# A change to a kernel

A Trainium2 kernel in Tile. Each change is traced through the code before it is run; then its result is given, and at the end why.

## The inputs

From the reference program:

~~~python
D_MODEL = 2048
BATCH = 1
SEQ = 512
DEPTH = 1
HEAD_DIM = 64
N_HEADS_SWA = 16
N_KV_SWA = 4
N_HEADS_SB = 16
WINDOW = 128
BLOCK = 128
MEM_LEN = 256
N_HEADS_MEM = 4
HEAD_DIM_MEM = D_MODEL // N_HEADS_MEM
D_SWA = N_HEADS_SWA * HEAD_DIM
D_KV_SWA = N_KV_SWA * HEAD_DIM
D_SB = N_HEADS_SB * HEAD_DIM
D_MIX = D_SWA + D_SB
D_IN = D_SWA + 2 * D_KV_SWA + 3 * D_SB
D_FF = -(-8 * D_MODEL // (3 * 256)) * 256
ALPHA = (2.0 * DEPTH) ** 0.25
BETA = (8.0 * DEPTH) ** -0.25
LN_EPS = 1e-5
RMS_EPS = 1e-6
kernel_name = "hymba_swa_sink_stickbreak_deepnorm_layer"
_first_inputs = setup_inputs
_narrow_inputs = setup_inputs
~~~

The reference program's inputs, by name, type and shape:

~~~text
x: float32 [1, 512, 2048]
mem: float32 [1, 256, 2048]
w_in: float32 [1, 2048, 4608]
sinks: float32 [1, 16]
g_swa: float32 [1, 1024]
g_sb: float32 [1, 1024]
w_o: float32 [1, 2048, 2048]
ln1_g: float32 [1, 2048]
ln1_b: float32 [1, 2048]
w_q_mem: float32 [1, 2048, 2048]
w_kv_mem: float32 [1, 2048, 4096]
w_o_mem: float32 [1, 2048, 2048]
ln2_g: float32 [1, 2048]
ln2_b: float32 [1, 2048]
w_gate_up: float32 [1, 2048, 11264]
w_down: float32 [1, 5632, 2048]
ln3_g: float32 [1, 2048]
ln3_b: float32 [1, 2048]
~~~

## The kernel

This version passes the check below. Parts that the changes do not touch are left out, as marked.

~~~python
from contextlib import ExitStack
import numpy as np
import concourse.bass as bass
import concourse.tile as tile
from concourse import mybir
from concourse._compat import with_exitstack
F32 = mybir.dt.float32
F32R = mybir.dt.float32r
AF = mybir.ActivationFunctionType
ALU = mybir.AluOpType
AX = mybir.AxisListType
P = 128
S = 512
D = 2048
NCH = D // P
NT = S // P
M = 256
FF = 5632
NFT = FF // P
ALPHA = 2.0 ** 0.25
# ... lines 21 to 33 stand in the diff
@with_exitstack
def layer(ctx, tc, io, out):
    nc = tc.nc
    ctx.enter_context(nc.allow_non_contiguous_dma(reason="layout"))
    ctx.enter_context(tc.manual_schedule(engines={mybir.EngineType.PE, mybir.EngineType.SP}))
    PS = bass.MemoryType.PSUM
# ... lines 40 to 50 stand in the diff
    def mtile(shape, name, dt=F32R):
        return pm.tile(shape, dt, tag="m", name=name)
    def ttile(role, shape, name, dt=F32):
# ... lines 54 to 61 stand in the diff
        return ps.tile([P, 2, 512], F32, tag="z", name=name, bufs=2)
    def ps_lin(name):
        return ps.tile([P, 512], F32, tag="lin", name=name, bufs=2)
    def ps_tr(name):
        return ps.tile([P, 512], F32, tag="tr", name=name)
    def ps_av(name):
        return ps.tile([P, 512], F32, tag="av", name=name)
    def four_banks(i, name):
        if i % 2 == 0:
            a, b = ps_z(f"{name}a"), ps_z(f"{name}b")
            return [a[:, 0], b[:, 0], a[:, 1], b[:, 1]]
        return [ps_lin(f"{name}a"), ps_lin(f"{name}b"), ps_tr(f"{name}c"), ps_av(f"{name}d")]
    def split(hi, lo, src):
        nc.scalar.copy(hi, src)
        return nc.vector.tensor_tensor(lo, src, f32(hi), op=ALU.subtract)
    def urgent(f, *args, **kw):
        with tc.high_priority():
            f(*args, **kw)
    def stage(src, name):
        st = pw.tile([P, 1024], F32, tag="ws", name=f"{name}s")
        nc.sync.dma_start(st, src)
        return st
    def unit(src, name):
        st = stage(src, name)
        hi = pw.tile([P, 1024], F32R, tag="wh", name=f"{name}h")
        lo = pw.tile([P, 1024], F32R, tag="wl", name=f"{name}l")
        latest[0] = split(hi, lo, st).ins
        return hi, lo
    latest = [None]
    def mm3(acc, lhs, rhs, first, last):
        lh, ll = lhs
        rh, rl = rhs
        nc.tensor.matmul(acc, lh, rh, start=first, stop=False)
        nc.tensor.matmul(acc, lh, rl, start=False, stop=False)
        nc.tensor.matmul(acc, ll, rh, start=False, stop=last)
# ... lines 97 to 101 left out
    def at(pair, *idx):
        return pair[0][idx], pair[1][idx]
    ALL = slice(None)
    def cs(i, w):
        return slice(i * w, (i + 1) * w)
    nc.scalar.preload_act_table_set("natural_log_exp_and_others")
    ident = const.tile([P, P], F32, name="ident")
# ... lines 109 to 130 left out
    for nb in range(2):
        acc = four_banks(nb, f"v{nb}")
        for u in range(8):
            if nb == 0 and u == 0:
                st, ws = pw.tile([P, 2, 512], F32, tag="ws", name="x0s"), pw.tile([P, 1024], F32, tag="ws", name="wvb0s")
                w = pw.tile([P, 1024], F32R, tag="wh", name="wvb0h"), pw.tile([P, 1024], F32R, tag="wl", name="wvb0l")
# ... lines 137 to 142 left out
            elif nb == 0:
                st = stage(io["xT"][u], f"x{u}").rearrange("p (c n) -> p c n", c=2)
# ... lines 145 to 155 left out
    acc = four_banks(0, "va")
# ... lines 157 to 165 left out
    def project(key, src, scale):
        name = key[0] + str(key[1])
        acc = ps_lin(f"pj{name}")
# ... lines 169 to 174 left out
        hl = gtile([P, 2, 512], name, F32R)
# ... lines 176 to 183 left out
    def load_mem():
        mh = [xtile(0, [P, 8, M], f"mh{i}") for i in range(2)]
        ml = [xtile(0, [P, 8, M], f"ml{i}") for i in range(2)]
        for u in range(4):
            st = stage(io["memT"][u], f"mem{u}").rearrange("p (c n) -> p c n", c=4)
# ... lines 189 to 203 left out
    def mem_values():
        load_mem()
        th = [xtile(1, [P, 8, M], f"mvh{i}") for i in range(2)]
# ... lines 207 to 210 left out
    class Head:
        def __init__(self, i):
            self.i = i
            self.o = None
# ... lines 215 to 242 left out
    class Stick:
        def __init__(self, p, n, head, avs):
            self.p, self.n, self.head, self.avs = p, n, head, avs
            self.needs = [("kb", p), ("qb", p)]
# ... lines 247 to 272 left out
        def parts(self):
            p, n = self.p, self.n
            def turn(kk):
                if kk == 0:
                    self.pth = ttile(2, [P, 1024], f"pbh{p}_{n}", F32R)
                    self.ptl = ttile(3, [P, 1024], f"pbl{p}_{n}", F32R)
                nn = min(2, n + 1 - kk)
                tr = ps_tr(f"trb{p}_{n}_{kk}")
                for i in range(nn):
                    for h in range(2):
                        nc.tensor.transpose(tr[:, cs(2 * i + h, P)], self.a[:, h, cs(kk + i, P)], ident)
                sl = slice(kk * 256, (kk + nn) * 256)
                urgent(split, self.pth[:, sl], self.ptl[:, sl], tr[:, :nn * 256])
# ... lines 286 to 297 left out
    class Window:
        def __init__(self, j, st, head):
            self.j, self.st, self.head = j, st, head
            self.needs = [("ka", j // 4), ("qa", j)]
        def scores(self):
            j, st = self.j, self.st
# ... lines 304 to 310 left out
            s4 = s.rearrange("p h (b n) -> p (h b) n", b=2)
# ... lines 312 to 333 left out
        def parts(self):
            j, st = self.j, self.st
# ... lines 336 to 338 left out
            def turn(b):
                s = self.s
                if b == 0:
                    self.pth = ttile(2, [P, 1024], f"pah{j}_{st}", F32R)
                    self.ptl = ttile(3, [P, 1024], f"pal{j}_{st}", F32R)
                tr = ps_tr(f"tra{j}_{st}_{b}")
                for i in range(len(kts(b))):
                    for h in range(2):
                        nc.tensor.transpose(tr[:, cs(2 * i + h, P)], s[:, h, b * 256 + i * P:b * 256 + (i + 1) * P], ident)
                w = len(kts(b)) * 256
                urgent(split, self.pth[:, b * 512:b * 512 + w], self.ptl[:, b * 512:b * 512 + w], tr[:, :w])
# ... lines 350 to 360 left out
    class Filler:
        def __init__(self):
            self.todo = []
            self.done = 0
        def add(self, gen):
            self.todo.append(gen)
        def run(self, n):
            while n > 0 and self.todo:
                try:
                    next(self.todo[0])
                    n -= 1
                    self.done += 1
                except StopIteration:
                    self.todo.pop(0)
# ... lines 375 to 377 left out
        def drain(self):
            while self.todo:
                self.run(1)
    fill = Filler()
    steps = []
# ... lines 383 to 394 left out
    for key in steps[0].needs:
# ... lines 396 to 398 left out
    for i in range(len(steps) + LAG + 2):
        pieces = steps[i - LAG].parts() if 0 <= i - LAG < len(steps) else []
# ... lines 401 to 406 left out
    for k in range(0, len(plan), 6):
        lo = max(k - 1, 0)
# ... lines 409 to 412 left out
        for i, pieces in enumerate(window, lo):
            for key in (steps[i].needs if i < len(steps) else []) + (steps[i + 1].needs if i + 1 < len(steps) else []):
                fill.until(key)
            for piece in pieces:
                piece()
                n += 1
                fill.run(base + quanta * n // count - fill.done)
    fill.drain()
    kth = [mtile([P, 4, M], f"kth{i}") for i in range(4)]
    ktl = [gtile([P, 4, M], f"ktl{i}", F32R) for i in range(4)]
    def kt(c):
        return kth[c // 4][:, c % 4], ktl[c // 4][:, c % 4]
    mixh = [mtile([P, 2, 512], f"mixh{i}") for i in range(8)]
    mixl = [mtile([P, 2, 512], f"mixl{i}") if i < 2 else ttile((0, 2, 3)[i % 3], [P, 2, 512], f"mixl{i}", F32R)
            for i in range(8)]
    def load_mix(u):
        st = stage(mix_d[u], f"mix{u}").rearrange("p (c n) -> p c n", c=2)
        split(mixh[u], mixl[u], st)
    for i, _ in enumerate(mem_project(io["w_mk"], "mk", kt)):
        if i % 16 == 15:
# ... lines 433 to 442 stand in the diff
                yield io["w_o"][nb, u], f"wo{nb}_{u}"
        for h in range(4):
            for nb in range(4):
                for u in range(2):
                    yield io["w_mo"][nb, h, u], f"wmo{nb}_{h}_{u}"
        for hp in range(2):
            for i2 in range(8):
                for h in (2 * hp, 2 * hp + 1):
                    yield io["w_mq"][h, i2], f"wmq{h}_{i2}"
        for half in range(2):
            for pair in range(2):
# ... lines 454 to 486 stand in the diff
    def ycol(t, nb):
        return y[t][nb // 2][:, cs(nb % 2, 512)]
    def residual(t, nb, acc):
        urgent(nc.vector.scalar_tensor_tensor, ycol(t, nb), ycol(t, nb), ALPHA, acc, op0=ALU.mult, op1=ALU.add)
    stats = {}
    def bn(name, t, nb):
        if (name, t) not in stats:
            stats[name, t] = sm.tile([P, 4, 6], F32, tag="bst", name=f"{name}st{t}", bufs=4)
        nc.vector.bn_stats(stats[name, t][:, nb], ycol(t, nb))
    for nb in range(4):
        acc = four_banks(nb, f"wo{nb}")
        for u in range(8):
            w = next_unit()
            for c in range(2):
                for t in range(NT):
                    k = 2 * u + c
                    lhs = (mixh[u][:, c, cs(t, P)], mixl[u][:, c, cs(t, P)])
                    mm3(acc[t], lhs, at(w, ALL, cs(c, 512)), k == 0, k == 15)
            if nb == 0:
                nc.sync.dma_start(y[u % 4][u // 4], io["x_nat"][u % 4, u // 4])
        for t in range(NT):
            residual(t, nb, acc[t])
            bn("n1", t, nb)
    def load_gb(gname, bname, tile_of=gtile):
        g = [tile_of([P, 1024], f"{gname}{i}", F32) for i in range(2)]
        b = [tile_of([P, 1024], f"{bname}{i}", F32) for i in range(2)]
        for i in range(2):
            nc.sync.dma_start(g[i], io[gname][cs(i, 1024)].partition_broadcast(P))
            nc.sync.dma_start(b[i], io[bname][cs(i, 1024)].partition_broadcast(P))
        return g, b
    def measure(name, ts, nbs):
        for t in ts:
            for nb in nbs:
# ... lines 520 to 526 stand in the diff
        mv = sm.tile([P, 4], F32, tag="mv", name=f"{name}mv{t}", bufs=4)
        nc.vector.bn_aggr(mv[:, 0:2], stats[name, t])
        mu, v, r0, r1 = (mv[:, i:i + 1] for i in range(4))
        nc.vector.tensor_scalar_add(v, v, LN_EPS)
        nc.scalar.activation(r0, v, AF.Ln)
        nc.scalar.activation(r0, r0, AF.Exp, scale=-0.5)
        nc.vector.scalar_tensor_tensor(r1, r0, v, r0, op0=ALU.mult, op1=ALU.mult)
        nc.vector.tensor_scalar(r1, r1, -0.5, 1.5, op0=ALU.mult, op1=ALU.add)
        nc.vector.tensor_tensor(r0, r0, r1, op=ALU.mult)
        return mu, r0
    def normalise(t, mu, r0, gb, shared, to):
        g, b = gb
        if shared:
# ... lines 540 to 546 stand in the diff
                nc.gpsimd.tensor_tensor(yn, yn, gc, op=ALU.mult)
                nc.scalar.mul(yn, yn, r0)
                nc.gpsimd.tensor_tensor(yn, yn, bc, op=ALU.add)
                continue
            nc.vector.scalar_tensor_tensor(yn, yc, mu, gc, op0=ALU.subtract, op1=ALU.mult)
            yield
            nc.vector.scalar_tensor_tensor(yn, yn, r0, bc, op0=ALU.mult, op1=ALU.add)
            yield
    def transposed(name):
        hh, hl = {}, {}
        def put(t, nb, bank):
            if nb not in hh:
                hh[nb] = xtile(nb // 2, [P, 4, 512], f"{name}h{nb}")
                hl[nb] = xtile(nb // 2, [P, 4, 512], f"{name}l{nb}")
            tr = bank(f"{name}tr{t}_{nb}")
            for c in range(4):
                o = (nb % 2) * 512 + c * P
                nc.tensor.transpose(tr[:, cs(c, P)], y[t][nb // 2][:, o:o + P], ident)
            urgent(split, hh[nb][:, :, cs(t, P)], hl[nb][:, :, cs(t, P)], tr.rearrange("p (c n) -> p c n", c=4))
            yield
# ... lines 567 to 570 left out
    def free_bank(name):
        spare.append(spare.pop(0))
        return spare[-1](name)
    class Side(Filler):
        def run(self, n):
            if self.todo:
                with tc.issue_after(latest[0]):
                    super().run(n)
    side = Side()
    gb = load_gb("ln1_g", "ln1_b", mtile)
    put, hc = transposed("h1")
    for t in range(NT):
        to = [mtile([P, 1024], f"y{t}_{i}", F32) if t == 1 else ttile(t, [P, 1024], f"y{t}_{i}") for i in range(2)]
        side.add(layer_norm(t, "n1", gb, to=to))
    for nb in range(2):
# ... lines 586 to 588 left out
        for nb in range(4):
# ... lines 590 to 600 left out
    side.drain()
    for nb in range(2, 4):
# ... lines 603 to 605 left out
    def keys(hp, i2):
        name = f"kq{hp}_{i2}"
        banks = (ps_lin, ps_lin), (ps_tr, ps_av)
        acc = [bank(f"{name}_{i}") for i, bank in enumerate(banks[i2 % 2])]
        spare[:] = banks[1 - i2 % 2]
        kh, kl = mtile([P, 2, 512], f"{name}h"), mtile([P, 2, 512], f"{name}l")
# ... lines 612 to 622 left out
    def soft(hp, t, sc):
        sc = sc.rearrange("p (h m) -> p h m", h=2)
        pr = otile(f"pr{hp}_{t}").rearrange("p (h m) -> p h m", h=2)
        nm = sm.tile([P, 2], F32, tag="nm", name=f"mnm{hp}_{t}")
        rs = sm.tile([P, 2], F32, tag="rs", name=f"mrs{hp}_{t}")
        nc.vector.tensor_reduce(nm, sc, axis=AX.X, op=ALU.max)
# ... lines 629 to 633 left out
        nc.vector.tensor_tensor(pr, pr, rs.unsqueeze(2).to_broadcast([P, 2, M]), op=ALU.mult)
        def turn(tr):
            for i in range(2):
                for m in range(2):
                    nc.tensor.transpose(tr[:, cs(2 * i + m, P)], pr[:, i, cs(m, P)], ident)
            for i in range(2):
                h = 2 * hp + i
                if h not in pth:
                    pth[h], ptl[h] = mtile([P, 2, 512], f"pmh{h}"), mtile([P, 2, 512], f"pml{h}")
                urgent(split, pth[h][:, :, cs(t, P)], ptl[h][:, :, cs(t, P)],
                       tr[:, cs(i, 256)].rearrange("p (m n) -> p m n", m=2))
# ... lines 645 to 652 left out
    for hp in range(2):
        acc = four_banks(0, f"s{hp}")
        for i2 in range(8):
            following = keys(*divmod(8 * hp + i2 + 1, 8)) if (hp, i2) != (1, 7) else None
            if i2 < 7:
                scores(acc, i2, kq, range(NT))
            kq = following if i2 < 7 else kq
            if hp == 1 and i2 in (2, 3, 4, 5):
                turns.pop(0)((ps_lin if i2 % 2 else ps_tr)(f"ptr0_{i2}"))
        last, kq = kq, following
        done = {}
        for ts in ((0, 2), (1, 3)):
            scores(acc, 7, last, ts[:1])
            scores(acc, 7, last, ts[1:])
            done.update((t, soft(hp, t, acc[t])) for t in ts)
        turns += [done[t] for t in range(NT)]
# ... lines 669 to 675 stand in the diff
            spare[:] = [ps_tr, ps_av, ps_lin, ps_lin] if pair == 1 else [ps_z1]
            for h in range(4):
                for j in range(2):
                    nb = 2 * pair + j
                    w = next_unit()
                    if turns and 2 * h + j >= TURN:
                        turns.pop(0)(ps_z1(f"ptr1_{h}_{j}"))
                    for c in range(2):
                        for i in range(2):
                            mm3(acc[2 * i + j], pmem(h, c, 2 * half + i), at(w, ALL, cs(c, 512)),
                                h == 0 and c == 0, h == 3 and c == 1)
                    side.run(SIDE2)
            for i in range(2):
                for j in range(2):
                    t, nb = 2 * half + i, 2 * pair + j
                    residual(t, nb, acc[2 * i + j])
            side.add(measure("n2", (2 * half, 2 * half + 1), (2 * pair, 2 * pair + 1)))
# ... lines 693 to 792 stand in the diff
def _tiles_ws(w):
    k, n = w.shape
    return np.ascontiguousarray(w.reshape(k // 1024, 8, P, n // P, P).transpose(3, 0, 2, 1, 4)).reshape(
        n // P, k // 1024, P, 1024)
def _tiles_as(w):
    k, n = w.shape
    return np.ascontiguousarray(w.reshape(k // 256, 2, P, n // 512, 512).transpose(3, 0, 2, 1, 4)).reshape(
        n // 512, k // 256, P, 1024)
def _arrange(inp):
    a = {k: np.asarray(v) for k, v in inp.items()}
    x, mem = a["x"][0], a["mem"][0]
    w_in = a["w_in"][0]
    order = [a_head(j, half) for j in range(8) for half in range(2)]
    rows = np.concatenate([np.arange(h * 64, h * 64 + 64) for h in order])
    r = {}
# ... lines 808 to 810 left out
    r["w_qa"] = _tiles_ws(w_in[:, :1024][:, rows])
    r["w_ka"] = _tiles_ws(w_in[:, 1024:1280])
    r["w_va"] = np.ascontiguousarray(w_in[:, 1280:1536].reshape(4, 4, P, 256).transpose(0, 2, 1, 3)).reshape(4, P, 1024)
    r["w_qb"] = _tiles_ws(w_in[:, 1536:2560])
    r["w_kb"] = _tiles_ws(w_in[:, 2560:3584])
    r["w_vb"] = _tiles_as(w_in[:, 3584:4608])
    w_o = a["w_o"][0]
    r["w_o"] = _tiles_as(np.concatenate([w_o[:1024][rows], w_o[1024:]], axis=0))
    r["g_mix"] = np.ascontiguousarray(
        np.concatenate([a["g_swa"][0][rows], a["g_sb"][0]]).reshape(16, P).T)
    r["sinks"] = np.ascontiguousarray(a["sinks"][0][order])
    w_kv = a["w_kv_mem"][0]
    r["w_mk"] = _tiles_ws(w_kv[:, :D])
    r["w_mv"] = _tiles_ws(w_kv[:, D:])
    wq = a["w_q_mem"][0].T
# ... lines 826 to 833 stand in the diff
    bd = np.zeros((P, P), np.float32)
    bd[:64, :64] = bd[64:, 64:] = 1.0 / 64
    r["bd"] = bd
    q = np.arange(P)[:, None]
    kk = np.arange(256)[None]
    far = np.float32(1e30)
    d0, d1 = q - kk, q + P - kk
    dm0 = np.where(d0 >= 0, d0, far).astype(np.float32)
    dm1 = np.where((d1 >= 0) & (d1 < P), d1, far).astype(np.float32)
    r["dmt"] = np.ascontiguousarray(np.stack([dm0, dm1], axis=1))
    return r
def kernel(**inputs):
    import concourse.bacc as bacc
    from concourse.bass_utils import run_bass_kernel_spmd
    arrays = _arrange(inputs)
    nc = bacc.Bacc("TRN2", target_bir_lowering=False, num_devices=1)
    io = {k: nc.dram_tensor(f"in_{k}", v.shape, mybir.dt.from_np(v.dtype), kind="ExternalInput").ap()
# ... lines 851 to 856 left out
~~~

## The check

Each version is built for the chip and then run in the instruction-level simulator with its race detector on. The run must end, and the outputs must be finite and agree with the reference within bounds. A version can fail by a data race, a semaphore race, a deadlock, NaN or inf, wrong values, a read of memory that it has not written, or a refusal by the build. The simulator fills memory that was never written with NaN and refuses most reads of bytes that still belong to an earlier tile. Tile gives a tile its slot at its first write; tiles of one tag take their slots in the order in which the code first writes them, while other ready work may be reordered; a deadlock over slots is found when the kernel is built. The race detector takes semaphore waits and drains, with what follows from them, as order. Queue order serves between TensorE's matmuls and transposes, except in the row-tile case below; on another engine it does not order a compute instruction's write after an earlier compute instruction's read, whatever the distance. It also counts as data races, when nothing orders them, two engines on one PSUM bank and 32-partition quadrant, reads included; two matmuls from different row tiles of one tiling mode into one bank and quadrant; and two Pool instructions in which different Q7 cores both read or both write the same 16 partitions, the cores being counted from each operand's start partition. A wait on an engine's compute instruction covers its earlier compute instructions. Most reads of SBUF or PSUM bytes last written under another tensor's name are refused, padding included.

## Change 1, to the kernel above

~~~diff
--- before.py
+++ after.py
@@ -21,13 +21,15 @@
 LN_EPS = 1e-5
 RMS_EPS = 1e-6
 MEM_SCALE = 512.0 ** -0.5
-FF_CHUNKS = [6, 6, 5, 3, 2]
+NB = FF // 512
+DOWN = [8, 8, 6]
+EARLY = 3
+LOADS = 2
 LAG = 2
 SIDE = 2
 SIDE2 = 2
 SIDE3 = 2
 AHEAD = 2
-HALVED = 2
 TURN = 2
 def a_head(j, half):
     return 4 * (2 * (j // 4) + half) + j % 4
@@ -40,11 +42,15 @@
     const = ctx.enter_context(tc.tile_pool(name="const", bufs=1))
     px = ctx.enter_context(tc.tile_pool(name="px", bufs=4))
     pm = ctx.enter_context(tc.tile_pool(name="pm", bufs=14))
+    sm = ctx.enter_context(tc.tile_pool(name="sm", bufs=2))
     pt = ctx.enter_context(tc.tile_pool(name="pt", bufs=2))
     pg = ctx.enter_context(tc.tile_pool(name="pg", bufs=4))
     pw = ctx.enter_context(tc.tile_pool(name="pw", bufs=3))
-    sm = ctx.enter_context(tc.tile_pool(name="sm", bufs=2))
-    ps = ctx.enter_context(tc.tile_pool(name="ps", bufs=1, space=PS))
+    banks = ctx.enter_context(ExitStack())
+    def open_banks(k):
+        banks.close()
+        return banks.enter_context(tc.tile_pool(name=f"ps{k}", bufs=1, space=PS, reuse_waits="tile"))
+    ps = open_banks(0)
     dram = ctx.enter_context(tc.tile_pool(name="dram", bufs=1, space=bass.MemoryType.DRAM))
     def xtile(half, shape, name, dt=F32R):
         return px.tile(shape, dt, tag=f"x{half}", name=name)
@@ -54,8 +60,8 @@
         return pt.tile(shape, dt, tag=f"t{role}", name=name)
     def gtile(shape, name, dt=F32):
         return pg.tile(shape, dt, tag="g", name=name)
-    def otile(name):
-        return sm.tile([P, 512], F32, tag="o", name=name, bufs=4)
+    def otile(name, dt=F32):
+        return sm.tile([P, 512], dt, tag="o", name=name, bufs=4)
     def f32(ap):
         return ap.bitcast(F32)
     def ps_z(name):
@@ -433,10 +439,6 @@
             load_mix(i // 16)
     vt = mem["v"]
     vo_d = dram.tile([4, 4, P, 1024], F32, name="vo_d")
-    chunks, at0 = [], 0
-    for n in FF_CHUNKS:
-        chunks.append(list(range(at0, at0 + n)))
-        at0 += n
     def coming():
         for nb in range(4):
             for u in range(8):
@@ -454,33 +456,100 @@
                 for h in range(4):
                     for nb in (2 * pair, 2 * pair + 1):
                         yield vo_d[nb, h], f"wvo{half}_{nb}_{h}"
-        def glu_units(prs, name):
-            for pr in prs:
-                for f in (2 * pr, 2 * pr + 1):
-                    for gu in range(2):
-                        for u in range(2):
-                            yield io["w_gu"][f, gu, u], f"wgu{name}{f}_{gu}_{u}"
-        def down_units(prs):
-            for nb in range(4):
-                for pr in prs:
-                    yield io["w_dn"][pr, nb], f"wdn{pr}_{nb}"
-        for half in range(2):
-            yield from glu_units(chunks[0][:HALVED], f"{half}_")
-        skip = HALVED
-        for ch in chunks[:-2]:
-            yield from glu_units(ch[skip:], "")
-            yield from down_units(ch)
-            skip = 0
-        yield from glu_units(chunks[-2] + chunks[-1], "")
-        yield from down_units(chunks[-2])
-    source = coming()
+        for n in range(EARLY):
+            for b in (0, 2):
+                for g in range(4):
+                    yield io["w_gu"][n, b, g], f"wge{n}_{b}_{g}"
+    def steps(name, src, groups, partial):
+        a, b = {}, {}
+        def load(tiles, make, blk, g):
+            def f():
+                tiles[g] = make(g)
+                nc.sync.dma_start(tiles[g], src(blk, g))
+            return f
+        def a_tile(g):
+            return gtile([P, 1024], f"{name}a{g}")
+        def b_tile(g):
+            return ttile(2 + g % 2, [P, 1024], f"{name}b{g}")
+        def st_tile(g):
+            return pw.tile([P, 1024], F32, tag="ws", name=f"{name}s{g}")
+        def hilo(src_):
+            hi = pw.tile([P, 1024], F32R, tag="wh", name=f"{name}h")
+            lo = pw.tile([P, 1024], F32R, tag="wl", name=f"{name}l")
+            split(hi, lo, src_)
+            return hi, lo
+        def add(dst, x):
+            nc.vector.tensor_tensor(dst, dst, x, op=ALU.add)
+        def summed(dst, x, g):
+            def f():
+                add(dst[g], x[g])
+                return hilo(dst[g])
+            return f
+        def plain(x, g, then=None):
+            def f():
+                w = hilo(x[g])
+                if then:
+                    add(then[g], x[g])
+                return w
+            return f
+        every = range(groups)
+        for g in every:
+            yield load(a, a_tile, 0, g), (lambda: None) if partial else plain(a, g)
+        for g in every:
+            st = {}
+            yield load(st, st_tile, 1, g), summed(a, st, g)
+        for g in every:
+            yield load(b, b_tile, 3, g), summed(a, b, g)
+        for g in every:
+            yield None, plain(b, g)
+        for g in every:
+            st = {}
+            yield load(st, st_tile, 1, g), summed(b, st, g)
+        if not partial:
+            for g in every:
+                st = {}
+                yield load(st, st_tile, 2, g), plain(st, g, then=a)
+            for g in every:
+                yield None, plain(a, g)
+        else:
+            for g in every:
+                st = {}
+                yield load(st, st_tile, 2, g), summed(a, st, g)
+    def weights():
+        queue = []
+        def make():
+            w = queue.pop(0)()
+            return [w] if w else []
+        for name, src, groups, partial in block_products:
+            for load, f in steps(name, src, groups, partial):
+                if load:
+                    load()
+                queue.append(f)
+                if len(queue) > LOADS:
+                    yield from make()
+        while queue:
+            yield from make()
+    def gate_up(n):
+        return lambda b, g: io["w_gu"][n, b, g]
+    def down(n, g0):
+        return lambda b, g: io["w_dn"][n, b, g0 + g]
+    full = list(range(EARLY, NB))
+    gu_order = [n for pair in zip(full, range(EARLY)) for n in pair] + full[EARLY:]
+    starts = [sum(DOWN[:i]) for i in range(len(DOWN))]
+    block_products = [(f"gu{n}", gate_up(n), 4, n < EARLY) for n in gu_order] + [
+        (f"dn{i}_{n}", down(n, starts[i] // 2), DOWN[i] // 2, False) for i in range(len(DOWN)) for n in range(2)]
+    def all_weights():
+        for n in coming():
+            yield unit(*n)
+        yield from weights()
+    source = all_weights()
     ahead = []
     def next_unit():
         while len(ahead) <= AHEAD:
-            n = next(source, None)
-            if n is None:
+            w = next(source, None)
+            if w is None:
                 break
-            ahead.append(unit(*n))
+            ahead.append(w)
         return ahead.pop(0)
     x0 = [xtile(0, [P, 2, 1024], f"x0_{t}", F32) for t in range(NT)]
     y = [[x0[t][:, i] for i in range(2)] for t in range(NT)]
@@ -520,7 +589,7 @@
                 bn(name, t, nb)
             yield
     def layer_norm(t, name, gb, shared=(), to=None):
-        yield from normalise(t, *moments(t, name), gb, shared, to or y[t])
+        yield from normalise(t, *moments(t, name), gb, shared, to)
         if to:
             y[t] = to
     def moments(t, name):
@@ -540,7 +609,8 @@
             neg = sm.tile([P, 4], F32, tag="nm", name=f"neg{t}")[:, :1]
             nc.gpsimd.tensor_scalar_mul(neg, mu, -1.0)
         for nb in range(4):
-            yc, yn = ycol(t, nb), to[nb // 2][:, cs(nb % 2, 512)]
+            yc = ycol(t, nb)
+            yn = to[nb // 2][:, cs(nb % 2, 512)] if to else yc
             gc, bc = g[nb // 2][:, cs(nb % 2, 512)], b[nb // 2][:, cs(nb % 2, 512)]
             if nb in shared:
                 nc.scalar.activation(yn, yc, AF.Identity, bias=neg)
@@ -669,7 +739,69 @@
     def pmem(h, c, t):
         return pth[h][:, c, cs(t, P)], ptl[h][:, c, cs(t, P)]
     gb2 = load_gb("ln2_g", "ln2_b")
-    put, hc = transposed("h2")
+    y_d = dram.tile([2, 2, P, 4, 512], F32, name="y_d")
+    early_d = dram.tile([EARLY, 2, P, 2, 512], F32, name="early_d")
+    f_d = dram.tile([len(DOWN), 7, 2, P, 2048], F32, name="f_d")
+    raw = {}
+    blocks = {}
+    def put(t, nb, bank):
+        key = (t // 2, nb // 2)
+        if key not in raw:
+            raw[key] = xtile(1, [P, 8, 256], f"hr{key[0]}{key[1]}", F32)
+        tr = bank(f"h2tr{t}_{nb}")
+        for c in range(4):
+            o = (nb % 2) * 512 + c * P
+            nc.tensor.transpose(tr[:, cs(c, P)], y[t][nb // 2][:, o:o + P], ident)
+        c0 = (nb % 2) * 4
+        urgent(nc.scalar.copy, raw[key][:, c0:c0 + 4, cs(t % 2, P)], tr.rearrange("p (c n) -> p c n", c=4))
+        yield
+    def block(name, tile_of):
+        hi, lo = tile_of(name + "h"), tile_of(name + "l")
+        blocks[name] = hi, lo
+        return hi, lo
+    def x_halves(half):
+        def of(name):
+            w = xtile(half, [P, 8, 256], name)
+            return [w[:, 0:4], w[:, 4:8]]
+        return of
+    def m_halves(name):
+        return [mtile([P, 4, 256], f"{name}{j}") for j in range(2)]
+    def split_block(name, src, hi, lo):
+        for j in range(2):
+            split(hi[j], lo[j], src[:, cs(j, 4)])
+            yield
+    def first_half(kh):
+        name = ("a11", "a12")[kh]
+        hi, lo = block(name, x_halves(0))
+        yield from split_block(name, raw[0, kh], hi, lo)
+    def combine(dst, f):
+        for j in range(2):
+            f(*(r[:, cs(j, 4)] for r in dst))
+            yield
+    def minus(out_, x, z):
+        nc.vector.scalar_tensor_tensor(out_, x, -1.0, z, op0=ALU.mult, op1=ALU.subtract)
+    def less(out_, x, z):
+        nc.vector.tensor_tensor(out_, x, z, op=ALU.subtract)
+    def second_half():
+        r11, r12, r21, r22 = (raw[k] for k in ((0, 0), (0, 1), (1, 0), (1, 1)))
+        yield from split_block("a22", r22, *block("a22", m_halves))
+        yield from combine((r22, r22, r21), less)
+        yield from split_block("s1", r22, *block("s1", m_halves))
+        yield from combine((r21, r11, r21), less)
+        yield from combine((r11, r22, r11), minus)
+        blocks["s2"] = m_halves("s2h"), x_halves(1)("s2l")
+        yield from split_block("s2", r11, *blocks["s2"])
+        yield from combine((r12, r12, r11), minus)
+        yield from split_block("s3", r21, *block("s3", m_halves))
+        yield from split_block("s4", r12, *block("s4", x_halves(1)))
+    def a_block(name, c):
+        hi, lo = blocks[name]
+        return hi[c // 4][:, c % 4], lo[c // 4][:, c % 4]
+    def keep(t):
+        for i in range(2):
+            nc.gpsimd.dma_start(y_d[:, i].rearrange("n p t c -> p n t c")[:, :, t],
+                                y[t][i].rearrange("p (n c) -> p n c", n=2))
+        yield
     for half in range(2):
         for pair in range(2):
             acc = four_banks(1 - pair, f"pvo{half}_{pair}")
@@ -693,100 +825,284 @@
         for i in range(2):
             side.add(layer_norm(2 * half + i, "n2", gb2))
         if half == 0:
+            for nb in range(4):
+                for i in range(2):
+                    side.add(put(i, nb, free_bank))
+                if nb % 2 == 1:
+                    side.add(first_half(nb // 2))
             for i in range(2):
-                for nb in range(4):
-                    side.add(put(i, nb, free_bank))
+                side.add(keep(i))
     spare[:] = [ps_tr, ps_av, ps_z1, ps_z1]
+    for nb in range(4):
+        for i in range(2):
+            side.add(put(2 + i, nb, free_bank))
     for i in range(2):
-        for nb in range(4):
-            side.add(put(2 + i, nb, free_bank))
-    def glu(fh, fl, ga, ua, name):
-        sg = otile(name)[:, :ga.shape[-1]]
-        nc.scalar.activation(sg, ga, AF.Silu)
-        nc.vector.tensor_tensor(sg, sg, ua, op=ALU.mult)
-        split(fh, fl, sg)
-    def gate_up(a, cols):
-        for u in range(2):
-            w = next_unit()
-            for c in range(8):
-                mm3(a, at(w, ALL, cs(c, P)), at(hc(8 * u + c), ALL, cols), u == 0 and c == 0, u == 1 and c == 7)
-            side.run(SIDE3)
-    def ftiles(pr):
-        return mtile([P, 2, 512], f"fh{pr}"), mtile([P, 2, 512], f"fl{pr}")
-    def swiglu(pr):
-        fh, fl = ftiles(pr)
-        for i in range(2):
-            acc = []
-            for gu in range(2):
-                acc.append(ps_lin(f"gu{2 * pr + i}_{gu}"))
-                gate_up(acc[gu], ALL)
-            glu(fh[:, i], fl[:, i], acc[0], acc[1], f"sg{pr}_{i}")
-        return fh, fl
-    def swiglu_halves(prs):
-        fs = [ftiles(pr) for pr in prs]
-        for half in range(2):
-            cols = cs(half, 256)
-            for pr, (fh, fl) in zip(prs, fs):
-                for i in range(2):
-                    f = 2 * pr + i
-                    acc = []
-                    for gu in range(2):
-                        acc.append(ps_lin(f"gh{f}_{gu}_{half}")[:, :256])
-                        gate_up(acc[gu], cols)
-                    glu(fh[:, i, cols], fl[:, i, cols], acc[0], acc[1], f"sg{pr}_{i}_{half}")
-            side.drain()
-        return fs
-    started = [False]
-    def down(prs, fs, blocks):
-        for nb in blocks:
-            acc = four_banks(nb, f"dn{prs[0]}_{nb}")
-            for i, pr in enumerate(prs):
-                w = next_unit()
-                for c in range(2):
-                    for t in range(NT):
-                        mm3(acc[t], at(fs[i], ALL, c, cs(t, P)), at(w, ALL, cs(c, 512)),
-                            i == 0 and c == 0, i == len(prs) - 1 and c == 1)
-                side.run(1)
-            for t in range(NT):
-                if started[0]:
-                    urgent(nc.vector.tensor_tensor, ycol(t, nb), ycol(t, nb), acc[t], op=ALU.add)
+        side.add(keep(2 + i))
+    side.add(second_half())
+    def product(acc, name, g, w, first, last, ts=(0, 1)):
+        for c in range(2):
+            ah, al = a_block(name, 2 * g + c)
+            wh, wl = at(w, ALL, cs(c, 512))
+            for t in ts:
+                for i, (l, r) in enumerate(((ah, wh), (ah, wl), (al, wh))):
+                    nc.tensor.matmul(acc[:, t], l[:, cs(t, P)], r, start=first and c == 0 and i == 0,
+                                     stop=last and c == 1 and i == 2, skip_group_check=True)
+    for n in range(EARLY):
+        es = [otile(f"ee{n}_{t}") for t in range(2)]
+        for j, name in enumerate(("a11", "a12")):
+            acc = ps_z(f"ge{n}_{j}")
+            for g in range(4):
+                product(acc, name, g, next_unit(), g == 0, g == 3)
+                side.run(SIDE3)
+            for t in range(2):
+                if j == 0:
+                    e = es[t]
+                    urgent(nc.scalar.copy, e, acc[:, t])
                 else:
-                    residual(t, nb, acc[t])
-        started[0] = True
-    fs = swiglu_halves(chunks[0][:HALVED])
-    gb = load_gb("ln3_g", "ln3_b")
-    for ch in chunks[:-2]:
-        fs += [swiglu(pr) for pr in ch[len(fs):]]
-        down(ch, fs, range(4))
-        fs = []
-    f1 = [swiglu(pr) for pr in chunks[-2]]
-    f2 = [swiglu(pr) for pr in chunks[-1]]
-    tc.keep_in_program_order(nc.scalar.preload_act_table_set("natural_log_exp_and_others"))
-    res = {}
-    def resident():
-        for pr in chunks[-1]:
-            for half in range(2):
-                wh, wl = xtile(half, [P, 2, 1024], f"rh{pr}_{half}"), xtile(half, [P, 2, 1024], f"rl{pr}_{half}")
-                for i in range(2):
-                    nb = 2 * half + i
-                    split(wh[:, i], wl[:, i], stage(io["w_dn"][pr, nb], f"wdn{pr}_{nb}"))
-                    res[pr, nb] = (wh[:, i], wl[:, i])
-                    yield
-    down(chunks[-2], f1, [0])
-    side.add(resident())
-    down(chunks[-2], f1, [1, 2, 3])
+                    e = otile(f"ec{n}_{t}")
+                    urgent(nc.vector.tensor_tensor, e, es[t], acc[:, t], op=ALU.add)
+                nc.gpsimd.dma_start(early_d[n, j][:, t], e)
     side.drain()
-    for t in range(NT):
-        acc = four_banks(t, f"dl{t}")
-        n = len(chunks[-1])
-        for nb in range(4):
-            for i, pr in enumerate(chunks[-1]):
-                for c in range(2):
-                    mm3(acc[nb], at(f2[i], ALL, c, cs(t, P)), at(res[pr, nb], ALL, cs(c, 512)),
-                        i == 0 and c == 0, i == n - 1 and c == 1)
-            urgent(nc.vector.tensor_tensor, ycol(t, nb), ycol(t, nb), acc[nb], op=ALU.add)
-            urgent(bn, "n3", t, nb)
-        for _ in layer_norm(t, "n3", gb, {2: (2, 3), 3: (3,)}.get(t, ())):
+    ps = open_banks(1)
+    PRODUCTS = [("a11", 0), ("s1", 1), ("s2", 0), ("s4", 1), ("s3", 0), ("a12", 2), ("a22", 0)]
+    F_BLOCKS = {"a11": 0, "a12": 1, "a22": 2, "s1": 3, "s2": 4, "s3": 5, "s4": 6}
+    tt, stt = nc.vector.tensor_tensor, nc.vector.scalar_tensor_tensor
+    hooks = {}
+    def at_step(block_, place, f):
+        block_, place = block_ + int(place // 7), place % 7
+        hooks.setdefault((block_, int(place), int(place % 1 * block_products[block_][2])), []).append(f)
+    def quad(name):
+        return ttile(0, [P, 2, 512], name)
+    class GateUp:
+        def __init__(self, i, n):
+            self.i, self.n, self.partial = i, n, n < EARLY
+        def begin(self):
+            if self.partial:
+                self.e1 = quad(f"e1_{self.n}")
+                nc.sync.dma_start(self.e1, early_d[self.n, 0])
+                self.cl = [otile(f"cl{self.n}_{t}") for t in range(2)]
+                for t in range(2):
+                    nc.sync.dma_start(self.cl[t], early_d[self.n, 1][:, t])
+        def end(self, place, acc):
+            n = self.n
+            if place == 0:
+                self.e1 = quad(f"e1_{n}")
+                urgent(nc.scalar.copy, self.e1, acc)
+            elif place == 1:
+                self.e5 = quad(f"e5_{n}")
+                urgent(nc.scalar.copy, self.e5, acc)
+            elif place == 2:
+                self.f = xtile(1, [P, 4, 512], f"f{n}", F32)
+                self.u2, self.u3 = self.f[:, 0:2], self.f[:, 2:4]
+                self.chained(self.u2, acc)
+            elif place == 3:
+                urgent(tt, self.u2, self.u2, acc, op=ALU.add)
+                if self.partial:
+                    for t in range(2):
+                        nc.scalar.activation(self.cl[t], self.cl[t], AF.Silu)
+                        stt(self.u2[:, t], self.u2[:, t], -1.0, self.cl[t], op0=ALU.mult, op1=ALU.mult)
+            elif place == 4:
+                self.chained(self.u3, acc)
+                tt(self.u3, self.u3, self.e5, op=ALU.add)
+            elif place == 5:
+                urgent(tt, self.e1, self.e1, acc, op=ALU.add)
+                nc.scalar.activation(self.e1, self.e1, AF.Silu)
+                stt(self.u2, self.u2, -1.0, self.e1, op0=ALU.mult, op1=ALU.mult)
+            elif place == 6:
+                if self.partial:
+                    urgent(tt, self.e1, self.e1, acc, op=ALU.add)
+                    acc = self.e1
+                urgent(nc.scalar.activation, self.e5, acc, AF.Silu)
+                urgent(stt, self.u3, self.u3, -1.0, self.e5, op0=ALU.mult, op1=ALU.mult)
+                for j, place in ((0, 0.5), (1, 1.25)):
+                    at_step(self.i + 1, place + (block_kinds[self.i + 1].partial and place == 0.5),
+                            lambda j=j: self.turn(j))
+        def chained(self, dst, acc):
+            if self.partial:
+                urgent(tt, dst, self.e1, acc, op=ALU.add)
+            else:
+                urgent(nc.scalar.copy, dst, acc)
+        def turn(self, j):
+            pr = 2 * self.n + j
+            bank = [ps.tile([P, 512], F32, tag=f"tr{k}", name=f"ftr{k}_{pr}") for k in range(2)]
+            for k in range(2):
+                for t in range(NT):
+                    o = (2 * j + k) * P
+                    nc.tensor.transpose(bank[k][:, cs(t, P)], self.f[:, t, o:o + P], ident)
+            x1 = otile(f"fx{pr}")
+            urgent(nc.scalar.copy, x1, bank[0])
+            a11, a21 = (x1[:, cs(h, 256)] for h in range(2))
+            a12, a22 = (bank[1][:, cs(h, 256)] for h in range(2))
+            chunk, slot = divmod(pr, 8)
+            def pieces(tile_):
+                return tile_.rearrange("p (b n) -> p b n", b=2)
+            def keep_blocks(b, hi, lo):
+                for k, v in enumerate((hi, lo)):
+                    nc.gpsimd.dma_start(f_d[chunk, b:b + 2, k].rearrange("b p n -> p b n")[:, :, cs(slot, 256)],
+                                        f32(pieces(v)))
+            s12, s34 = otile(f"fs12_{pr}"), otile(f"fs34_{pr}")
+            less(s12[:, 0:256], a22, a21)
+            minus(s12[:, 256:512], s12[:, 0:256], a11)
+            less(s34[:, 0:256], a11, a21)
+            minus(s34[:, 256:512], a12, s12[:, 256:512])
+            first = otile(f"fa{pr}", F32R)
+            split(first[:, 0:256], first[:, 256:512], a11)
+            nc.gpsimd.dma_start(f_d[chunk, 0].rearrange("k p n -> p k n")[:, :, cs(slot, 256)], f32(pieces(first)))
+            for b, src_ in ((1, bank[1]), (3, s12), (5, s34)):
+                hi, lo = otile(f"fh{b}_{pr}", F32R), otile(f"fl{b}_{pr}", F32R)
+                split(hi, lo, src_)
+                keep_blocks(b, hi, lo)
+    class Down:
+        partial = False
+        def __init__(self, i, chunk, n):
+            self.i, self.chunk, self.n = i, chunk, n
+            self.last = chunk == len(DOWN) - 1
+        def begin(self):
+            self.y11, self.y21 = load_q(self, 0, 0, quad), load_q(self, 0, 1, quad)
+            def rest():
+                u = xtile(1, [P, 4, 512], f"yu{self.i}", F32)
+                nc.gpsimd.dma_start(u, y_d[self.n, 1])
+                self.y12, self.y22 = u[:, 0:2], u[:, 2:4]
+            if self.chunk == 0 and self.n == 0:
+                at_step(self.i, 1.5, rest)
+            else:
+                rest()
+        def update(self, y_, acc, first, op):
+            if first and self.chunk == 0:
+                urgent(stt, y_, y_, ALPHA, acc, op0=ALU.mult, op1=op)
+            else:
+                urgent(tt, y_, y_, acc, op=op)
+        def end(self, place, acc):
+            if place == 0:
+                self.update(self.y11, acc, True, ALU.add)
+            elif place == 1:
+                self.update(self.y22, acc, True, ALU.subtract)
+            elif place == 2:
+                self.update(self.y12, acc, True, ALU.subtract)
+            elif place == 3:
+                self.update(self.y12, acc, False, ALU.subtract)
+                self.done(self.y12, 1, 0)
+            elif place == 4:
+                self.update(self.y22, acc, False, ALU.subtract)
+                self.done(self.y22, 1, 1)
+            elif place == 5:
+                self.update(self.y11, acc, False, ALU.add)
+                self.done(self.y11, 0, 0)
+            elif place == 6:
+                self.update(self.y21, acc, True, ALU.add)
+                self.done(self.y21, 0, 1)
+        def done(self, y_, nh, th):
+            if not self.last:
+                nc.gpsimd.dma_start(y_d[self.n, nh][:, cs(th, 2)], y_)
+                return
+            for t in range(2):
+                final[2 * th + t, 2 * nh + self.n] = y_[:, t]
+                urgent(bn, "n3", 2 * th + t, 2 * nh + self.n)
+    final = {}
+    def load_q(self, nh, th, tile_of):
+        q = tile_of(f"yq{self.i}_{nh}{th}")
+        nc.gpsimd.dma_start(q, y_d[self.n, nh][:, cs(th, 2)])
+        return q
+    class Last(Down):
+        def begin(self):
+            pass
+        def fetch(self):
+            def m(name):
+                return mtile([P, 2, 512], name, F32)
+            def t3(name):
+                return ttile(3, [P, 2, 512], name)
+            self.y11, self.y21 = load_q(self, 0, 0, m), load_q(self, 0, 1, m)
+            self.y12, self.y22 = load_q(self, 1, 0, m), load_q(self, 1, 1, t3)
+    def ycol(t, nb):
+        return final[t, nb]
+    block_kinds = [GateUp(i, n) for i, n in enumerate(gu_order)]
+    for i in range(len(DOWN)):
+        for n in range(2):
+            kind = Last if (i, n) == (len(DOWN) - 1, 1) else Down
+            block_kinds.append(kind(len(block_kinds), i, n))
+    last = block_kinds[-1]
+    def f_blocks(chunk, before):
+        size = DOWN[chunk] * 256
+        def get(tiles, name, k):
+            at0 = 0
+            for ft, o, w in tiles:
+                nc.sync.dma_start(f32(ft)[:, o:o + w], f_d[chunk, F_BLOCKS[name], k][:, at0:at0 + w])
+                at0 += w
+        def fetch(name, k, state):
+            hl = "hl"[k]
+            if name in ("a11", "a12", "s4") or (name, k) == ("s2", 1):
+                tiles = [(xtile(0 if name[0] == "a" else 1, [P, 2048], f"{name}{hl}{chunk}"), 0, size)]
+            elif size == 2048:
+                tiles = [(mtile([P, 1024], f"{name}{hl}{chunk}_{j}"), 0, 1024) for j in range(2)]
+            else:
+                if "rest" not in state:
+                    state["rest"] = mtile([P, 1024], f"{name}r{chunk}")
+                tiles = [(mtile([P, 1024], f"{name}{hl}{chunk}"), 0, 1024), (state["rest"], 512 * k, size - 1024)]
+            get(tiles, name, k)
+            state[k] = tiles
+        def rows(state, k, c):
+            o = c * 256
+            for ft, o0, w in state[k]:
+                if o < w:
+                    return ft[:, o0 + o:o0 + o + 256]
+                o -= w
+        for j, (name, _) in enumerate(PRODUCTS):
+            state = {}
+            for k in range(2):
+                at_step(before, 2 + 1.5 * j + 0.75 * k, lambda name=name, k=k, state=state: fetch(name, k, state))
+            down_blocks[chunk, name] = lambda c, state=state: (rows(state, 0, c), rows(state, 1, c))
+    down_blocks = {}
+    hold = {}
+    def a_block(name, c):
+        if hold["chunk"] is None:
+            hi, lo = blocks[name]
+            return hi[c // 4][:, c % 4], lo[c // 4][:, c % 4]
+        return down_blocks[hold["chunk"], name](c)
+    for i, kind in enumerate(block_kinds):
+        hold["chunk"] = getattr(kind, "chunk", None)
+        chunk = 0 if hold["chunk"] is None else hold["chunk"] + 1
+        following = block_kinds[i + 1] if i + 1 < len(block_kinds) else None
+        if following and getattr(following, "chunk", None) != hold["chunk"]:
+            f_blocks(chunk, i)
+        groups = block_products[i][2]
+        if kind is last:
+            def load_last_gb():
+                hold["gb"] = load_gb("ln3_g", "ln3_b", mtile)
+            at_step(i, 3.4, load_last_gb)
+        elif following is last:
+            at_step(i, 4.4, last.fetch)
+        kind.begin()
+        acc, begun = {}, set()
+        for place, (name, role) in enumerate(PRODUCTS):
+            if kind.partial and place in (0, 5):
+                continue
+            if role not in acc:
+                acc[role] = ps.tile([P, 2, 512], F32, tag=f"z{(i + role) % 3}", name=f"zz{i}_{role}")
+            z = acc[role]
+            fresh = role not in begun
+            begun.add(role)
+            if kind is last and place == 6:
+                ws = [next_unit() for _ in range(groups)]
+                for t in range(2):
+                    for g in range(groups):
+                        product(z, name, g, ws[g], False, g == groups - 1, (t,))
+            else:
+                for g in range(groups):
+                    for f in hooks.pop((i, place, g), ()):
+                        f()
+                    product(z, name, g, next_unit(), fresh and g == 0, g == groups - 1)
+            kind.end(place, z)
+            if kind is last and place == 4:
+                tc.keep_in_program_order(nc.scalar.preload_act_table_set("natural_log_exp_and_others"))
+            if kind is last and place == 5:
+                for t in range(2):
+                    for _ in layer_norm(t, "n3", hold["gb"]):
+                        pass
+                    for nb in range(4):
+                        nc.sync.dma_start(out[cs(t, P), cs(nb, 512)], ycol(t, nb))
+    assert not hooks
+    for t in range(2, NT):
+        for _ in layer_norm(t, "n3", hold["gb"], {2: (2, 3), 3: (3,)}[t]):
             pass
         for nb in range(4):
             nc.sync.dma_start(out[cs(t, P), cs(nb, 512)], ycol(t, nb))
@@ -826,8 +1142,10 @@
     r["w_mq"] = np.ascontiguousarray(wq.reshape(4, 4, P, 8, 256).transpose(0, 3, 2, 1, 4)).reshape(4, 8, P, 1024)
     r["w_mo"] = np.ascontiguousarray(_tiles_as(a["w_o_mem"][0])).reshape(4, 4, 2, P, 1024)
     w_gu = a["w_gate_up"][0]
-    r["w_gu"] = np.ascontiguousarray(np.stack([_tiles_ws(w_gu[:, :FF]), _tiles_ws(w_gu[:, FF:])], axis=1))
-    r["w_dn"] = np.ascontiguousarray(_tiles_as(a["w_down"][0]).transpose(1, 0, 2, 3))
+    r["w_gu"] = np.ascontiguousarray(w_gu.reshape(2, 4, 2, P, 2, NB, 512).transpose(5, 0, 4, 1, 3, 2, 6)).reshape(
+        NB, 4, 4, P, 1024)
+    r["w_dn"] = np.ascontiguousarray(a["w_down"][0].reshape(NFT // 4, 2, 2, P, 2, 2, 512).transpose(
+        5, 2, 4, 0, 3, 1, 6)).reshape(2, 4, NFT // 4, P, 1024)
     for n in ("ln1_g", "ln1_b", "ln2_g", "ln2_b", "ln3_g", "ln3_b"):
         r[n] = np.ascontiguousarray(a[n][0])
     r["ident"] = np.eye(P, dtype=np.float32)
~~~

### Trace

1. Hunks in order.
- Constants: `FF_CHUNKS`, `HALVED` go; `NB = 11`, `DOWN = [8, 8, 6]`, `EARLY = 3`, `LOADS = 2` arrive.
- Pools: `sm` moves before `pt`; PSUM comes from `open_banks(k)`, closed and reopened once.
- `otile` gains a dtype and stays `[P, 512]`, tag `"o"`, `bufs=4`.
- Weight stream: `coming()` ends in 24 early units, then `weights()` builds combined weight blocks in tags g, t2, t3, ws, wh, wl.
- `layer_norm` and `normalise` work in place when `to` is None.
- `put`, `first_half`, `second_half`, `keep`: raw transposes in x1; blocks in x0, m, x1; `y_d`, `early_d`, `f_d` in DRAM.
- FFN: seven-product block scheme, `GateUp`, `Down`, `Last`, hooks, PSUM tags z0..z2 and tr0, tr1.
- `_arrange`: `w_gu` as (NB, 4, 4, P, 1024), `w_dn` as (2, 4, 11, P, 1024).

2. Algebra. `w_gu` block = 2*kh + gu, so 0=B11, 1=B12, 2=B21, 3=B22. The stream gives B11; B11+B12; B11+B12+B22; B22; B22+B12; B21; the sum of all four. The left operands are a11; s1=A22-A21; s2=-s1-A11; s4=-A12-s2; s3=A11-A21; a12; a22. This is the Winograd form with the signs of A12, A22, B12 and B21 flipped, so columns 2 come out negated. `GateUp.end` multiplies by `-1.0` at places 5 (3 if partial) and 6, and `Down.end` subtracts for y12 and y22. Column 1 is P1+P2 and U3+P4, both added. The signs agree.

3. Down layout. `w_dn` splits K as (11, c, kh, P), so K tile = 4q+2c+kh. `turn` takes tile 2*pr+k from `bank[k]`, with pr=2q+c. They match; `F_BLOCKS` matches the write starts 0, 1, 3, 5.

4. PSUM. Pool 0: z 2x2, lin 2, tr 1, av 1 = 8 banks. Pool 1: three z tags of 2 banks plus tr0 and tr1 = 8. Block i+1 role 0 uses z(i+1)%3, which block i last reads at place 3. In `turn`, `less(s12[:, 0:256], a22, a21)` has a22 in PSUM and a21 in SBUF, so only one tensor input is from PSUM, which is what the Trainium skill's PSUM page allows VectorE.

5. Side work before the early products. After half 0 the queue holds 4+16+8+4+2 = 34 steps; (1,0) runs 16, 4 are added, (1,1) runs 16. Left over are the two keeps and 4 measures, so a11 and a12 are complete before `product(acc, "a11", ...)` is traced. Then 4+16+8+2+18 more are queued; 48 run in 24 units and `side.drain()` ends the rest. The gb2 readers end near unit 13, while the first a tile is loaded at unit 22. Closed.

6. x1 slots in `second_half`: four raws fill them. s2l follows the last use of r22; s4h and s4l follow r11 and r21. m: a22 4, s1 4, s2h 2, s3 4 = 14, exactly `bufs=14`, with y[1] released by `keep(1)`. Closed.

7. x1 in the gate-up phase: s2l, s4h, s4l and one `f` = 4. Thus `self.f = xtile(1, ...)` at place 2 of a block needs the previous block's `f` released, which both turns must have read.

8. Tag o. Does `turn` fit four slots? Alone: x1, s12, s34, first are live = 4; then hi for b=1 takes x1's slot after the split of a11, and lo takes first's after its DMA. It fits, exactly, when nothing else holds an o slot.

9. What else holds one? `gu_order` is [3, 0, 4, 1, 5, 2, 6, ...], so block 1 is n=0, partial. Its `begin()` runs `self.cl = [otile(f"cl{self.n}_{t}") for t in range(2)]` and writes both by `nc.sync.dma_start(self.cl[t], ...)`. Their last reader is `stt(self.u2[:, t], self.u2[:, t], -1.0, self.cl[t], ...)`, in `end` at place 3. Two o slots are held from the beginning of block 1 through place 3.

10. When are block 0's turns? `end(6)` of block 0 registers `((0, 0.5), (1, 1.25))`. With block 1 partial, j=0 moves to 1.5 and j=1 stays at 1.25. With 4 groups the keys are (1,1,2) for j=0 and (1,1,1) for j=1. Both are popped inside place 1 of block 1, after the cl loads and before place 3.

11. Slots by hand in turn(1), traced at block 1, place 1, g=1:
- cl0_0: slot 1; cl0_1: slot 2.
- fx7, by `urgent(nc.scalar.copy, x1, bank[0])`: slot 3.
- fs12_7, by `less(s12[:, 0:256], a22, a21)`: slot 4.
- fs34_7, by `less(s34[:, 0:256], a11, a21)`: a fifth tile, with no slot free.
Earlier o tiles (es, ec) can all drain through their DMAs, so they do not matter; the count is five live tiles against four.

12. Could one of the four be released first? fx7 is read by the very `less` that writes s34, and again by `split(first...)`. fs12_7 is read by `minus(s34[:, 256:512], a12, s12[:, 256:512])` and by the split for b=3, whose hi and lo come later in the same tag. Only cl0_0 or cl0_1 can free a slot, so s34 waits for the place 3 `stt`.

13. Can place 3 proceed without s34? Tensor work keeps program order: `manual_schedule(engines={PE, SP})`. After g=1 of place 1, PE reaches g=2, where turn(0) transposes into new tr0 and tr1 tiles. Those tags have one buffer each. The old `bank[1]` is still to be read by `minus(s34[:, 256:512], a12, ...)` and by the b=1 split, both behind s34's slot. PE stops at those transposes; places 2 and 3 stand after them. The accumulators that u2 needs are never formed, `stt` never runs, and cl is never released. Step 7 gives a second link: block 1's u2 needs an x1 slot that only the completed turn(0) transposes release.

14. Is there an escape by reordering? cl's `activation` with Silu can run early, but it does not release cl. `high_priority` moves ready work only, and s34 is never ready. Tag order also forbids putting cl behind s34: cl is written first in the code and its DMA is on in-order SP. The cycle s34 -> cl -> stt -> PE place 3 -> PE turn(0) -> tr1 -> s34 holds on every schedule.

15. Remaining places, briefly. The fetch for chunk 0 at block 10, place 2 needs n≤3, which is stored by then. Chunk 2 uses m 3+2+3+3 = 11 plus 3 for `Last.fetch` = 14; the four ln3 tiles at 3.4 take the slots of s1 and s2h. t3 holds one b tile plus y22. All hooks are popped, so `assert not hooks` holds.

16. Weighing. Values, layouts, PSUM and the other tags close. The o tag does not: two cl tiles plus x1, s12, s34 need five slots of four, in a cycle through the in-order tensor queue. It first occurs in the first partial block. The forecast is a slot deadlock, found at build; the effect of the `reuse_waits` option is on the PSUM pool only and does not supply an o slot.

Verdict before the run: it deadlocks (chance of passing: 4 in 100).

### Result

The version deadlocked.

~~~text
DeadlockException: Deadlock detected!
Tile fs34_7_12580 (needed by I-12583, InstTensorTensor from kernel.py::784) is waiting for a slot of tag 'o' of pool 'sm' (bufs=4); all of that tag's slots are held by cl0_0_12543, cl0_1_12544, fs12_7_12579, fx7_12577.
Tile ftr1_6_12627 (needed by I-12632, InstMatmult from kernel.py::931) is waiting for a slot of tag 'tr1' of pool 'ps1' (bufs=1); all of that tag's slots are held by ftr1_7_12568.
Tile gu0h_12688 (needed by I-12690, InstTensorCopy from kernel.py::81) is waiting for a slot of tag 'wh' of pool 'pw' (bufs=3); all of that tag's slots are held by gu0h_12551, gu0h_12610, gu0h_12669.
Tile gu0s3_12830 (needed by I-12831, InstDMACopy from kernel.py::468) is waiting for a slot of tag 'ws' of pool 'pw' (bufs=3); all of that tag's slots are held by gu0s0_12775, gu0s1_12793, gu0s2_12811.
If the tiles on a line above must be live at the same time, raise bufs= for their tag or give some of them another tag.
  line 1171, in kernel: with tile.TileContext(nc) as tc:
~~~

## Trying a fix

Step 11 of the trace found this fault. The message's first line names it: `fs34_7` waits on tag o while `cl0_0`, `cl0_1`, `fs12_7` and `fx7` hold all four slots. Its `tr1` line is step 13's link. The loads in `begin` must move behind both turns.

~~~diff
--- before.py
+++ after.py
@@ -881,7 +881,4 @@
                 self.e1 = quad(f"e1_{self.n}")
                 nc.sync.dma_start(self.e1, early_d[self.n, 0])
-                self.cl = [otile(f"cl{self.n}_{t}") for t in range(2)]
-                for t in range(2):
-                    nc.sync.dma_start(self.cl[t], early_d[self.n, 1][:, t])
         def end(self, place, acc):
             n = self.n
@@ -896,4 +893,8 @@
                 self.u2, self.u3 = self.f[:, 0:2], self.f[:, 2:4]
                 self.chained(self.u2, acc)
+                if self.partial:
+                    self.cl = [otile(f"cl{n}_{t}") for t in range(2)]
+                    for t in range(2):
+                        nc.sync.dma_start(self.cl[t], early_d[n, 1][:, t])
             elif place == 3:
                 urgent(tt, self.u2, self.u2, acc, op=ALU.add)
~~~

Both turns of the previous block are traced in place 1, so their tiles can now drain before `cl` is written at the end of place 2. The `stt` calls at place 3 release `cl` before the next block's turns, leaving each turn its four slots. No memory is added. The SP queue may wait for the turn's stores, which need no later load. The remaining risk is a race or wrong value in the later blocks, which the build fault kept from running. Chance of passing: 66 in 100.

The patched version passed the check.

The passed run confirms that loading both `cl` tiles at the end of place 2, behind both turns, breaks the slot cycle, and that nothing later in the build or simulation fails; the patched version was not run on a chip. The patch cures the fault for the check. It gives up part of the loads' lead over their use at place 3. A hook at place 2, set by `at_step`, would be another place for them. The "must" before the patch is too strong: as the message says, a higher `bufs` or another tag for `cl` are other ways, if the memory allows.

## Why change 1 failed

The deciding rule comes from the check: a tile takes its slot at its first write, and tiles of one tag are first written in code order. The `cl` loads and the turns of `GateUp` that run between them and their use are both new with the change. PE and SP keep program order under `manual_schedule`, so no reordering could bring the consumer ahead of the turns.

On a chip. The build stops while the instructions are being ordered, so no program exists and nothing reaches a chip.

The trace in hindsight. The forecast was right, and steps 9 to 13 decided it.

Step 5 is false in its counts. "4+16+8+4+2" = 34 should be 2+16+8+4+2 = 32, because `measure` yields once per t and the first pair's two steps run during the second pair. For the same reason "4 are added" after (1,0) should be 2, and the 4 in "4+16+8+2+18 more" are the 2 measure steps left over and the 2 of the last pair. "Left over are the two keeps and 4 measures" should be 2 measure steps only. "gb2 readers end near unit 13" should be about unit 10, since 4+16 = 20 steps go at two per unit. `side.drain()` has no steps left to end, as 48 steps fill 24 units exactly. a11 and a12 are still complete in time.

The patched version settles the doubts of steps 2 to 4, 6 and 15 as far as the simulator check reaches.

To carry over. When a tile is written early and read for the last time much later, count its tag's live tiles together with those of every deferred hook traced in between, and follow whether the last reader can be reached while a hook waits for a slot.
